# A change to a kernel

A Trainium2 kernel in Tile. Each change is traced through the code before it is run; then its result is given, and at the end why.

## The inputs

From the reference program:

~~~python
D_MODEL = 1024
BATCH = 1
SEQ = 256
DEPTH = 2
D_MIX = D_MODEL
HEAD_DIM = 64
A_HEADS = 4
A_WIDTH = A_HEADS * HEAD_DIM
A_CHUNK = 128
B_HEADS = 8
B_DK = 64
B_DV = 64
B_WIDTH = B_HEADS * B_DV
B_CONV = 4
B_CHUNK = 64
C_HEADS = 4
C_DK = 32
C_DV = 64
C_KEY = C_HEADS * C_DK
C_WIDTH = C_HEADS * C_DV
C_RANK = 16
C_TAU = 16.0
C_CHUNK = 64
D_FF = 2816
ALPHA = (2.0 * DEPTH) ** 0.25
BETA_INIT = (8.0 * DEPTH) ** -0.25
EPS = 1e-5
SPLITS = (A_WIDTH, A_WIDTH,
          3 * B_WIDTH, B_WIDTH, B_HEADS, B_HEADS,
          C_KEY, C_KEY, C_WIDTH, C_WIDTH, C_RANK)
D_IN = sum(SPLITS)
DEPTH_2 = 1
MIX_WIDTH = D_MODEL
A_WIDTH_2 = MIX_WIDTH // 2
B_WIDTH_2 = MIX_WIDTH - A_WIDTH_2
A_HEADS_2 = A_WIDTH_2 // HEAD_DIM
B_HEADS_2 = B_WIDTH_2 // (2 * HEAD_DIM)
DIL_PATTERNS = ((128, 1), (512, 4), (2048, 16))
BAND_BLOCK = 128
Q_BLOCK = 128
N_EXPERTS = 32
TOP_K = 4
D_FF_2 = D_MODEL
SWIGLU_LIMIT = 7.0
SWIGLU_ALPHA = 1.702
MOE_BLOCK = 128
RMS_EPS = 1e-6
def setup_inputs(seed=0):
    out = dict(first_inputs(seed))
    for name, value in second_inputs(seed + 1).items():
        if name != "x":
            out[name + "_2"] = value
    return out
def setup_inputs(seed=0):
    import zlib
    import numpy as np
    out = dict(_drawn_inputs(seed))
    spreads = {}
    factors = {'sgu_ln_g': 5.6,
     'sgu_ln_b': 8.0,
     'gla_gate_up': 2.705,
     'gla_gate_b': 5.015,
     'gla_norm_g': 2.787,
     'norm1_g_2': 3.433,
     'a_q_norm_g_2': 8.0,
     'a_k_norm_g_2': 8.0,
     'b_q_norm_g_2': 6.852,
     'b_k_norm_g_2': 6.672,
     'lambda_q1_2': 62.232,
     'lambda_k1_2': 200.0,
     'lambda_q2_2': 3.185,
     'diff_norm_g_2': 4.298,
     'b_router_2': 17.279,
     'b_gate_up_2': 38.856,
     'b_down_2': 48.944,
     'norm2_g_2': 2.814}
    for name, (base, spread) in spreads.items():
        noise = np.random.default_rng([zlib.crc32(name.encode()), seed]).standard_normal(out[name].shape)
        drawn = base * np.exp(spread * noise) if base else spread * noise
        out[name] = jnp.asarray(drawn.astype(out[name].dtype))
    for name, factor in factors.items():
        out[name] = (out[name] * factor).astype(out[name].dtype)
    return out
~~~

## The kernel

This version passes the check below. Parts that the changes do not touch are left out, as marked.

~~~python
import itertools
import math
from contextlib import ExitStack
import concourse.bass as bass
import concourse.tile as tile
from concourse import mybir
from concourse._compat import with_exitstack
F32 = mybir.dt.float32
F32R = mybir.dt.float32r
AF = mybir.ActivationFunctionType
OP = mybir.AluOpType
AX = mybir.AxisListType
PSUM = bass.MemoryType.PSUM
P = 128
D = 1024
KD = D // P
T = 256
# ... lines 18 to 21 left out
def drain(steps):
    for _ in steps:
        pass
def v8(x):
    return x.rearrange("p (h i) -> p h i", h=8)
class Kernel:
    def __init__(self, ctx, tc, a, out):
# ... lines 29 to 39 left out
        for name in ("wh", "wl"):
            setattr(self, name, pool(name, 4, reuse_waits="tile"))
# ... lines 42 to 44 left out
    def n(self, s):
        self.uid += 1
        return f"{s}_{self.uid}"
    def bank(self, tag="m"):
# ... lines 49 to 51 left out
    def consts(self):
        nc, c = self.nc, self.const
        with self.tc.tile_pool(name="cscratch", bufs=1) as tmp:
            self.make_consts(tmp)
        self.xn = [self.keep.tile([P, D], F32, name=f"xn{t}") for t in range(2)]
        self.xT = self.xp.tile([P, KD, 2 * T], F32R, tag="xT", name="xT")
    def make_consts(self, tmp):
# ... lines 59 to 61 left out
        self.ident = c.tile([P, P], F32, name="ident")
        nc.vector.tensor_scalar(self.ident, io, 0.0, None, op0=OP.is_equal)
# ... lines 64 to 66 left out
    def mix_consts(self, tmp, io):
        nc, c = self.nc, self.modp
        def iota(shape, pattern, base=0, mult=0, name=None):
# ... lines 70 to 76 left out
        self.same = c.tile([P, P], F32, name="same")
        nc.vector.tensor_scalar(self.same, f64, p64, None, op0=OP.is_equal)
        self.incl = c.tile([P, P], F32, name="incl")
        nc.vector.scalar_tensor_tensor(self.incl, io, 0.0, self.same, op0=OP.is_ge, op1=OP.mult)
        self.after = c.tile([P, P], F32, name="after")
        nc.vector.scalar_tensor_tensor(self.after, io, 0.0, self.same, op0=OP.is_lt, op1=OP.mult)
# ... lines 83 to 96 left out
        self.ms = c.tile([P, 64], F32, name="ms")
        nc.vector.tensor_scalar(self.ms, fi, pm, None, op0=OP.is_gt)
        f16 = iota([P, 8], [[16, 8]], name="f16")
        lo = tmp.tile([P, 8], F32, name="lo16")
        nc.vector.tensor_scalar(lo, f16, pc, None, op0=OP.is_le)
# ... lines 102 to 154 left out
    def row_into(self, r, src, queue=None):
        (queue or self.nc.gpsimd).dma_start(r, bass.AP(tensor=src.tensor, offset=src.offset, ap=[[0, P], [1, src.shape[-1]]]))
    def rows(self, pool, src, width, name, queue=None):
# ... lines 158 to 179 left out
    def to_T(self, src, t, ks=range(KD), psum=None, halves=None):
        nc = self.nc
        ks = list(ks)
        for at in range(0, len(ks), 4):
# ... lines 184 to 211 left out
    def up_pieces(self, w1, w3, c, small=False):
        src = [w[:, c * 256 : (c + 1) * 256].rearrange("(k p) f -> p k f", p=P) for w in (w1, w3)]
# ... lines 214 to 217 left out
    def up_ahead(self, w1, w3, small=False, low=None):
        halves = self.up_pieces(w1, w3, 0, small)
        return halves, (self.split(x, low) for x in halves[0])
    def ffn(self, w1, w3, w2, ln_g, ln_b, defer=2, extra=2, ahead=None, then=None, hook={}, after=None):
# ... lines 222 to 225 left out
        with self.tc.tile_pool(name=self.n("ffn"), bufs=2, reuse_waits="tile") as pool:
            acc = [[self.bank() for _ in range(2)] for _ in range(2)]
            def up(c):
                halves, hl = ahead if c == 0 else (self.up_pieces(w1, w3, c), None)
# ... lines 230 to 258 left out
            def down(c, gT):
                r = self.piece(w2[c * 256 : (c + 1) * 256, :].rearrange("(k p) f -> p k f", p=P))
                late = c >= NCH - defer
                pools = (pool, "dh", 2 * extra), (pool, "dl", 2 * extra)
                for j in range(2):
                    h, l = self.split(r[:, j : j + 1], pools=pools if c >= NCH - extra else None)
                    if late:
                        kept.append((gT, j, h, l))
                    for t in range(1 if late else 2):
                        for q in range(2):
                            products(gT, j, t, q, h, l, c == 0 and j == 0, (c in (0, NCH - 1)) and j == 1)
                        if c == 0 and j == 1:
                            self.residual(acc[t], t, 2.0 * ALPHA)
# ... lines 272 to 302 left out
    def natural_parts(self, srcs, n, q, low=None):
        r = self.raw_half()
        v = r[:, : 4 * n].rearrange("p (k f) -> p k f", k=4)
        at = 0
# ... lines 307 to 360 left out
    def mixing(self, l, ahead, after):
        nc, a, tc = self.nc, self.a, self.tc
        cols = lambda c0, c1: a["w_in"][l][:, c0:c1]
        with tc.tile_pool(name=self.n("mix"), bufs=1, reuse_waits="tile") as mp, tc.tile_pool(name=self.n("md"), bufs=1, space=bass.MemoryType.DRAM) as dp:
# ... lines 365 to 406 left out
            drain(fill)
# ... lines 408 to 415 left out
            def products(ks, t, qs):
                for k in ks:
                    xh, xl = (self.xT[:, k, at + t * P : at + (t + 1) * P] for at in (0, T))
                    for q in qs:
                        h, lo = (x[:, 0, q * 512 : (q + 1) * 512] for x in hl[k - 2])
# ... lines 421 to 446 left out
    def out_gemm(self, acc, w, xT, ks, first, last, scale=None, gain=None):
        nc = self.nc
        for k0 in ks:
# ... lines 450 to 452 left out
            for j in range(2):
                h, lo = self.split(r[:, j : j + 1])
# ... lines 455 to 472 left out
    def gate_out(self, o, gate, heads, dst):
        nc = self.nc
        hv = lambda x: x.rearrange("p (h i) -> p h i", h=heads)
        sq = self.b2("osq")[:, : heads * 64]
# ... lines 477 to 479 left out
        nc.vector.tensor_tensor(sq, o, gate, op=OP.mult)
# ... lines 481 to 574 left out
        S = [None] * 4
# ... lines 576 to 621 left out
    def unit(self, x, bias):
        nc = self.nc
        sq = self.b4("sq").rearrange("p (b i) -> p b i", b=4)
# ... lines 625 to 649 left out
    def ada(self, r, pool):
# ... lines 651 to 655 left out
        src = a["b_ada_2"]
        nc.gpsimd.dma_start(br, bass.AP(tensor=src.tensor, offset=src.offset + r * 2048, ap=[[512, 4], [0, 32], [1, 512]]))
        acc = pool.tile([P, 4, 512], F32, tag="ada", name=self.n("ada"))
# ... lines 659 to 688 left out
    def mod_out(self):
        self.mods = self.ctx.enter_context(self.tc.tile_pool(name="mods", bufs=1, space=bass.MemoryType.DRAM)).tile([3, 4, 512], F32, name="mods")
# ... lines 691 to 693 left out
    def mod_row(self, r, ix):
        src = self.mods[ix // 2, 2 * (ix % 2) : 2 * (ix % 2) + 2].rearrange("a f -> (a f)")
# ... lines 696 to 716 left out
        for at, val in ((2.0, math.log(2.0)), (3.0, math.log(1.5))):
# ... lines 718 to 723 left out
    def mod_norm(self, t, src, A, B, h, sq, halves=None):
        nc = self.nc
        ss = self.sp.tile([P, 1], F32, tag="mn_s", name=self.n("mn_s"), bufs=2)
        nc.scalar.activation(sq, src, AF.Square, accum_out=ss)
        r = self.rstd(self.sp, ss, 1e-6, scale=1.0 / D)
        hs = [slice(q * 512, (q + 1) * 512) for q in range(2)]
        for s in hs:
            nc.vector.tensor_tensor(h[:, s], src[:, s], A[:, s], op=OP.mult)
        for s in hs:
            nc.vector.scalar_tensor_tensor(h[:, s], h[:, s], r, B[:, s], op0=OP.mult, op1=OP.add)
        self.to_T(h, t, halves=halves)
    def attention_loads(self, ap):
        nc, a = self.nc, self.a
        gt = ap.tile([P, P], F32, name="gt")
        nc.gpsimd.memset(gt, 0.0)
        for i, name in enumerate(("a_q_norm_g_2", "a_k_norm_g_2", "b_q_norm_g_2", "b_k_norm_g_2")):
            for c in range(2):
                nc.sync.dma_start(gt[i : i + 1, c * 64 : c * 64 + 64], a[name])
        lq = ap.tile([P, 4, 64], F32, name="lq")
        for i, name in enumerate(("lambda_q1_2", "lambda_k1_2", "lambda_q2_2", "lambda_k2_2")):
            self.row_into(lq[:, i], a[name][0], nc.sync)
        dg = self.rows(ap, a["diff_norm_g_2"][0], 128, "dg", nc.sync)
        self.att_par = gt, lq, dg
    def route_loads(self, pool, scratch):
        nc, a = self.nc, self.a
        wr = scratch.tile([P, KD, 32], F32, name="wr")
        nc.gpsimd.dma_start(wr, a["w_router_2"][0].rearrange("(k p) e -> p k e", p=P))
        br = self.rows(pool, a["b_router_2"][0], 32, "br")
        w = pool.tile([P, KD, 2, 32], F32R, name="wrs")
        nc.scalar.activation(w[:, :, 0], wr, AF.Copy)
        nc.vector.tensor_tensor(w[:, :, 1], wr, w[:, :, 0].bitcast(F32), op=OP.subtract)
        self.route_par = br, w.rearrange("p k s e -> p k (s e)")
    def attention(self, after_norm, scratch, ob, ahead):
        nc, a = self.nc, self.a
        with self.tc.tile_pool(name="att", bufs=1, reuse_waits="tile") as ap:
            gt, lq, dg = self.att_par
            s01, s23, x2 = self.slot(), self.slot(), self.slot([P, KD, 2 * T], F32R)
# ... lines 761 to 778 left out
            nc.tensor.transpose(b[:, :P], gt, self.ident)
# ... lines 780 to 788 left out
            nc.vector.scalar_tensor_tensor(nlam, ls[:, 1:2], -0.2, ls[:, 0:1], op0=OP.add, op1=OP.subtract)
            nc.vector.tensor_scalar(dg, dg, 0.8, None, op0=OP.mult)
            def qk(i, w, col):
                out = qkT[i]
                sq = square(squares[i] if i in squares else scratch())
                nc.scalar.activation(sq, w, AF.Square)
                ss = ap.tile([P, 16], F32, tag="qss", name=self.n("qss"), bufs=2)
                nc.vector.tensor_reduce(ss, sq.rearrange("p t (h i) -> p (t h) i", h=8), AX.X, OP.add)
                r = self.rstd_wide(ap, ss, 1e-6, 1.0 / 64)
                nc.vector.tensor_tensor(sq.rearrange("p t (h i) -> p (t h) i", h=8), w.rearrange("p t (h i) -> p (t h) i", h=8),
                                        r[:, :, None].to_broadcast([P, 16, 64]), op=OP.mult)
                def turn():
                    for t in range(2):
                        b = self.bank()
                        for p in range(4):
                            nc.tensor.transpose(b[:, p * P : (p + 1) * P], sq[:, t, p * P : (p + 1) * P], self.ident)
                        nc.scalar.activation(out[:, :, t * P : (t + 1) * P], b.rearrange("p (a i) -> p a i", a=4), AF.Copy, scale=gcol[:, col : col + 1])
                return out, turn
            def values(i, v):
                w = self.natural([cols(i)], 512)
                for t in range(2):
                    nc.scalar.activation(v[t], w[:, t], AF.Copy)
                return v
            parts = ((0, slice(0, P)), (1, slice(P, 384)))
            def scores(q, k, rows, p, bias):
# ... lines 814 to 817 left out
                probs.append(s)
# ... lines 819 to 827 left out
            def transposed(s):
                b = self.bank()
                for i in range(3):
                    nc.tensor.transpose(b[:, i * P : (i + 1) * P], s[:, i * P : (i + 1) * P], self.ident)
                eT = ap.tile([P, 384], F32, tag="eT", name=self.n("eT"), bufs=3)
                nc.scalar.activation(eT, b[:, :384], AF.Copy)
                return eT
            kept = {}
            def a_scores(p):
                for hd in (2 * p, 2 * p + 1):
                    s, den = scores(qa, ka, slice(hd % 2 * 64, hd % 2 * 64 + 64), p, self.biasA[:, hd])
                    for t, cs in parts:
                        nc.vector.tensor_scalar(s[:, cs], s[:, cs], den[:, t : t + 1], None, op0=OP.mult)
                    kept[hd] = s
            def a_values(p):
                eT = [transposed(kept[2 * p + c]) for c in range(2)]
                o = self.bank()
                for c in range(2):
                    r, hd = slice(c * 64, c * 64 + 64), 2 * p + c
# ... lines 847 to 849 left out
                hi, lo = xk(p)[:, 0:T], xk(p)[:, T:]
                nc.scalar.activation(hi, o[:, :T], AF.Copy)
                nc.vector.tensor_tensor(lo, o[:, :T], hi.bitcast(F32), op=OP.subtract)
            def b_scores(hd):
                s0, d0 = scores(qb, kb, slice(0, 64), hd, self.biasB[:, hd])
                s1, d1 = scores(qb, kb, slice(64, 128), hd, self.biasB[:, hd])
                nc.vector.tensor_scalar(d1, d1, nlam, None, op0=OP.mult)
                for t, cs in parts:
                    nc.vector.tensor_scalar(s0[:, cs], s0[:, cs], d0[:, t : t + 1], None, op0=OP.mult)
                    nc.vector.scalar_tensor_tensor(s0[:, cs], s1[:, cs], d1[:, t : t + 1], s0[:, cs], op0=OP.mult, op1=OP.add)
                kept[hd] = s0
            def b_values(hd):
# ... lines 862 to 867 left out
                oc = slice(hd * P, (hd + 1) * P)
# ... lines 869 to 874 left out
            def b_turn(t):
                b = self.bank()
                for k in range(4):
                    nc.tensor.transpose(b[:, k * P : (k + 1) * P], ob[t][:, k * P : (k + 1) * P], self.ident)
                v = b.rearrange("p (k i) -> p k i", k=4)
                hi = xT2[4][:, :, t * P : (t + 1) * P]
                nc.scalar.activation(hi, v, AF.Copy)
                nc.vector.tensor_tensor(xT2[4][:, :, T + t * P : T + (t + 1) * P], v, hi.bitcast(F32), op=OP.subtract)
            def at(*steps):
                stages.append(lambda: [f(*x) for f, *x in steps])
            qb, turn = qk(3, w3, 2)
            at(), at((turn,))
            w4 = self.natural([cols(4)], 512)
            self.rows2 = after_norm()
            gain2 = self.gain_rows(self.rows2[0], "norm2_g_2", scratch())
            next(gain2)
            kb, turn = qk(4, w4, 3)
            at(), at((turn,))
            next(gain2)
            values(5, vb)
            at((b_scores, 0)), at((b_scores, 1))
            w0 = self.natural([cols(0)], 512)
            qa, turn = qk(0, w0, 0)
            at((b_values, 0), (b_scores, 2)), at((turn,), (b_values, 1))
            w1 = self.natural([cols(1)], 512)
            ka, turn = qk(1, w1, 1)
            at((b_scores, 3), (b_values, 2)), at((turn,))
# ... lines 902 to 908 left out
            acc = [self.wide() for _ in range(2)]
            at((a_scores, 1)), at((a_values, 0)), at((a_scores, 2)), at((a_values, 1), (a_scores, 3))
            at((a_values, 2)), at((a_values, 3))
            drain(self.out_gemm(acc, a["w_out_2"][0], xk, (4, 6, 0), True, False, 1.0, g1))
            r = self.scaled(self.piece(a["w_out_2"][0][2 * P : 4 * P, :].rearrange("(k p) f -> p k f", p=P)), g1)
            hl = [self.split(r[:, j : j + 1]) for j in range(2)]
            for t in range(2):
                for q in range(2):
                    for k in (2, 3):
                        xh, xl = (xk(k)[:, o + t * P : o + (t + 1) * P] for o in (0, T))
                        h, lo = (x[:, 0, q * 512 : (q + 1) * 512] for x in hl[k - 2])
                        for x, w, stop in ((xh, h, False), (xh, lo, False), (xl, h, k == 3)):
                            nc.tensor.matmul(acc[t][:, q], x, w, start=False, stop=stop, skip_group_check=True)
        return acc
    def moe_consts(self):
        nc, c = self.nc, self.const
        self.i64 = c.tile([P, 64], F32, name="i64")
        nc.gpsimd.iota(self.i64, pattern=[[1, 64]], base=0, channel_multiplier=0, allow_small_or_imprecise_dtypes=True)
        self.before = c.tile([P, P], F32, name="before")
        nc.vector.tensor_tensor(self.before, self.causal, self.ident, op=OP.subtract)
        self.ones = c.tile([P, P], F32, name="ones")
        nc.vector.memset(self.ones, 1.0)
        self.eye32 = c.tile([P, 32], F32, name="eye32")
        nc.vector.tensor_reduce(self.eye32, self.ident.rearrange("p (j e) -> p e j", j=4), AX.X, OP.add)
    def route(self, mp, acc, rb):
        nc, a = self.nc, self.a
        E = 32
        br, wr = self.route_par
        x3 = self.raw2.tile([P, KD, 2 * T], F32R, tag="raw2", name=self.n("xT3"))
        halves = [x3[:, 0:4], x3[:, 4:8]]
        self.prefetch(5)
        self.moe_tiles()
        b = self.bank()
# ... lines 942 to 948 stand in the diff
                nc.tensor.matmul(c, wr[:, k], x, start=(k == 0), stop=(k == KD - 1))
            lt = mp.tile([64, 2 * P], F32, name=self.n("lT"))
# ... lines 951 to 956 stand in the diff
        ix = mp.tile([P, 2, 8], mybir.dt.uint32, name="ix")
        for t in range(2):
            nc.vector.tensor_tensor(lg[:, t], w[:, t], br, op=OP.add)
            nc.vector.max(top[:, t], lg[:, t])
            nc.vector.max_index(ix[:, t], top[:, t], lg[:, t])
        ixf = mp.tile([P, 2, 8], F32, name="ixf")
        nc.vector.tensor_copy(ixf, ix)
        one, mask = self.one, self.mask
        wide = lambda x: x.to_broadcast([P, 2, 4, E])
        nc.vector.tensor_tensor(one, wide(self.i64[:, None, None, :E]), wide(ixf[:, :, 0:4, None]), op=OP.is_equal)
        nc.vector.tensor_reduce(mask, one.rearrange("p t j e -> p t e j"), AX.X, OP.add)
        b = self.bank()
        nc.tensor.matmul(b[:, 0:E], self.before, mask[:, 0], start=True, stop=True)
        nc.tensor.matmul(b[:, E : 2 * E], self.before, mask[:, 1], start=True, stop=False)
        nc.tensor.matmul(b[:, E : 2 * E], self.ones, mask[:, 0], start=False, stop=True)
        pv = self.place
        nc.vector.scalar_tensor_tensor(pv, b[:, : 2 * E].rearrange("p (t e) -> p t e", t=2), 1.0, mask, op0=OP.add, op1=OP.mult)
        nc.vector.tensor_scalar(pv, pv, -1.0, None, op0=OP.add)
    def gates(self):
        nc, mo, top, one, mask, E = self.nc, self.sp, self.top, self.one, self.mask, 32
        neg = mo.tile([P, 2], F32, name="neg")
        nc.vector.tensor_scalar(neg, top[:, :, 0], -1.0, None, op0=OP.mult)
        ex, den = mo.tile([P, 2, 4], F32, name="ex"), mo.tile([P, 2], F32, name="den")
# ... lines 980 to 982 left out
        nc.vector.tensor_tensor(ex, ex, den[:, :, None].to_broadcast([P, 2, 4]), op=OP.mult)
        nc.vector.tensor_tensor(one, one, ex[:, :, :, None].to_broadcast([P, 2, 4, E]), op=OP.mult)
        nc.vector.tensor_reduce(self.gate, one.rearrange("p t j e -> p t e j"), AX.X, OP.add)
# ... lines 986 to 988 left out
        cnt = mo.tile([P, E + 1], F32, name="cnt")
        nc.vector.tensor_copy(cnt[:, :E], c)
        nc.vector.tensor_reduce(cnt[:, E:], cnt[:, :E], AX.X, OP.max)
        self.cnt = mo.tile([P, E + 1], mybir.dt.int32, name="cnti")
        nc.vector.tensor_copy(self.cnt, cnt)
    def moe_order(self):
        for e in range(33):
            if e < 32:
                yield from ((self.gu_piece(e, i), (0, 2)) for i in range(4))
            if e:
                yield from ((self.dn_piece(e - 1, q), (0, 2, 3, 4) if e == 32 and q else (0, 4)) for q in range(2))
    def gu_piece(self, e, i):
        x = self.a["w_gate_up_2"][0]
        if isinstance(e, int):
            return x[e][i * 256 : (i + 1) * 256, :].rearrange("(p j) f -> p j f", j=2)
        return x[bass.ds(e, 1), i * 256 : (i + 1) * 256, :].rearrange("o (p j) f -> p (o j) f", j=2)
# ... lines 1005 to 1009 left out
    def slot(self, shape=(P, 4096), dtype=F32):
        return self.slotp.tile(list(shape), dtype, tag="slot", name=self.n("slot"))
    def moe_slots(self):
        self.turn = itertools.count()
        while True:
            for name in ("rawE", "xp", "slotp", "raw", "slotp", "raw", "raw2", "slotp", "raw2"):
                if name == "raw":
                    yield self.raw_pair()
                else:
                    tag = {"xp": "xT", "slotp": "slot"}.get(name, name)
                    yield getattr(self, name).tile([P, 4096], F32, tag=tag, name=self.n("rawm"))
    def prefetch(self, n, queue=None):
        for _ in range(n):
            (src, cuts), r = next(self.order), next(self.slots)
            v = r.rearrange("p (k f) -> p k f", k=src.shape[1])
            for k0, k1 in itertools.pairwise(cuts):
                (queue or self.nc.sync).dma_start(v[:, k0:k1], src[:, k0:k1])
            self.ready.append(v)
    def moe_piece(self, src):
        if src is not None:
            v = self.raw_pair().rearrange("p (k f) -> p k f", k=src.shape[1])
            self.nc.sync.dma_start(v, src)
            return v
        if not self.ready:
            self.prefetch(1)
        return self.ready.pop(0)
# ... lines 1036 to 1061 stand in the diff
                j = slice(32 * (2 * b + c), 32 * (2 * b + c) + 32)
                nc.tensor.matmul(gu[c * 64 : c * 64 + 64, b], sel[j], self.bgu[j], start=True, stop=False)
        for i in range(4):
            r = self.moe_piece(src(i))
            for j in range(2):
                k = 2 * i + j
# ... lines 1068 to 1074 stand in the diff
        nc.scalar.activation(s, g, AF.Sigmoid, scale=1.702)
        nc.vector.tensor_scalar(u, gu[:, 1], 7.0, -7.0, op0=OP.min, op1=OP.max)
        nc.vector.scalar_tensor_tensor(u, u, 1.0, g, op0=OP.add, op1=OP.mult)
        nc.vector.tensor_tensor(u, u, s, op=OP.mult)
    def act_T(self, td):
        av = self.mu.rearrange("p (m s) -> p s m", s=4)
        for s in range(4):
            self.nc.tensor.transpose(td[:, s * P : (s + 1) * P], av[:, s], self.ident)
# ... lines 1083 to 1113 stand in the diff
            for c in range(2):
                cs = slice(c * 512, (c + 1) * 512)
                if c:
                    nc.scalar.activation(self.xn[t][:, cs], acc[t][c], AF.Copy)
                else:
                    nc.vector.tensor_copy(self.xn[t][:, cs], acc[t][c])
                nc.sync.dma_start(self.out[0, t * P : (t + 1) * P, cs], self.xn[t][:, cs])
    def overflow(self, acc):
        nc, tc, a, mo = self.nc, self.tc, self.a, self.mo2
        most = nc.values_load(self.cnt[0:1, 32:33], min_val=0, max_val=T)
        with tc.If(most > 64):
            with tc.For_i(0, 32, 1) as e:
                have = nc.values_load(self.cnt[0:1, bass.ds(e, 1)], min_val=0, max_val=T)
                def part(r):
                    sel = mo.tile([P, 64], F32, tag="osel", name=self.n("osel"))
                    nc.vector.tensor_copy(sel, self.eye32[:, bass.ds(e, 1)].to_broadcast([P, 64]))
                    pl = mo.tile([P, 2, 1], F32, tag="opl", name=self.n("opl"))
                    gt = mo.tile([P, 2, 1], F32, tag="ogt", name=self.n("ogt"))
# ... lines 1132 to 1146 stand in the diff
                with tc.If(have > 128):
                    part(2)
                    part(3)
# ... lines 1150 to 1221 stand in the diff
        self.moe_consts()
        self.load_x()
        ffn = lambda l, i, ln, **k: self.ffn(a[f"ffn{i}_w1"][l], a[f"ffn{i}_w3"][l], a[f"ffn{i}_w2"][l], a[f"ln{ln}_g"][l], a[f"ln{ln}_b"][l], ahead=self.ahead, **k)
        to_ffn = lambda l, i: lambda: self.up_ahead(a[f"ffn{i}_w1"][l], a[f"ffn{i}_w3"][l], low=nc.gpsimd)
        columns = lambda srcs, n: lambda: (None, (x for q in range(2) for x in self.natural_parts(srcs, n, q, nc.gpsimd)))
        def with_ada(r, f, *x, loads=lambda: None, **k):
            with tc.tile_pool(name=self.n("ada"), bufs=1, reuse_waits="tile") as pool:
                steps = self.ada(r, pool)
                f(*x, hook={c: lambda c=c: (next(steps, None), c == 1 and loads()) for c in range(11)}, **k)
        self.ahead = None
        for l in range(2):
            with tc.tile_pool(name=self.n("par"), bufs=1) as pool:
                w = a["w_in"][l]
                with_ada(2 * l, ffn, l, 1, 1, loads=lambda: self.mixing_loads(l, pool), after=columns([w[:, 2560:2832], w[:, 3344:3360]], 288))
# ... lines 1236 to 1241 left out
        rb = self.dense.enter_context(tc.tile_pool(name="rowp", bufs=1, side="right", reuse_waits="tile"))
        rows = lambda *ixs: [self.mod_row(rb.tile([P, D], F32, tag=f"row{i}", name=f"row{ix}"), ix) for i, ix in enumerate(ixs)]
        rows1 = rows(1, 0)
        h = [rb.tile([P, D], F32, tag=f"h{t}", name=f"h{t}") for t in range(2)]
        with tc.tile_pool(name="bias", bufs=1, side="right", reuse_waits="tile") as bp:
            scratch = lambda: bp.tile([P, D], F32, tag="sq", name=self.n("sq"))
            self.route_loads(rb, bp)
            self.attention_loads(bp)
            gain1 = self.gain_rows(rows1[0], "norm1_g_2", scratch())
            next(gain1)
            ffn(1, 2, 3, defer=2, extra=1, after=columns([a["w_in_2"][0][:, 1536:2048]], 512), then=lambda t: self.mod_norm(t, self.xn[t], *rows1, h[t], scratch()),
                hook={3: lambda: self.second_consts(bp), 5: lambda: next(gain1)})
# ... lines 1254 to 1256 left out
        with tc.tile_pool(name="route", bufs=1, reuse_waits="tile") as rt:
            self.route(rt, acc, rb)
        self.dense.close()
        self.prefetch(1)
        with tc.tile_pool(name="mo2", bufs=1, side="right", reuse_waits="tile") as self.mo2:
            self.moe()
class Gdn:
    def __init__(self, kernel):
        self.k, self.nc, self.mp, self.dp = kernel, kernel.nc, kernel.mp, kernel.dp
        self.b2, self.b4, self.bank, self.held = kernel.b2, kernel.b4, kernel.bank, kernel.held
    def gates(self, n1, dtb, nega):
# ... lines 1268 to 1276 left out
        nc.vector.scalar_tensor_tensor(lb, xg[:, :, 0:8], 0.0, e[:, :, 0:8], op0=OP.min, op1=OP.subtract)
# ... lines 1278 to 1284 left out
        for t in range(2):
            for c, lhs in enumerate((k.incl, k.after, k.half[:, 0], k.half[:, 1])):
# ... lines 1287 to 1292 left out
        for t in range(2):
# ... lines 1294 to 1300 left out
            self.Fs.append(v8(self.held("F", "Fs", 4)))
            self.Fi.append(v8(self.held("F", "Fi", 4)))
            nc.gpsimd.tensor_tensor(self.Fs[t], d, bc(k.ms[:, None, :], [P, 8, 64]), op=OP.mult)
            nc.gpsimd.tensor_tensor(self.Fi[t], d, bc(k.mi[:, None, :], [P, 8, 64]), op=OP.mult)
    def pairs(self, A, B, t, out):
        banks = [self.bank()[:, :256].rearrange("p (a i) -> p a i", a=4) for _ in range(2)]
        for p in range(4):
            for c in range(2):
                for h in range(2):
                    r, cs = slice(h * 64, h * 64 + 64), slice(c * 64, c * 64 + 64)
                    self.nc.tensor.matmul(banks[h][cs, p], A[t][r, p, cs], B[t][r, p, cs], start=True, stop=True)
        for h in range(2):
            self.nc.vector.tensor_tensor(out[:, h::2], banks[h], out[:, h::2], op=OP.mult)
    def triangles(self, K):
# ... lines 1315 to 1319 left out
        for t in range(2):
            Bo = self.Bo[t]
            self.pairs(K, K, t, Bo)
            bd = v8(self.b2("bd"))
            nc.vector.tensor_tensor(bd.rearrange("p h (b i) -> p h b i", b=4), Bo.rearrange("p h (b i) -> p h b i", b=4),
                                    bc(self.k.m4[:, None, :, None], [P, 8, 4, 16]), op=OP.mult)
            nc.vector.tensor_reduce(self.Bc[:, t], bd.rearrange("p h (b i) -> p h i b", b=4), AX.X, OP.add)
            nc.scalar.dma_start(self.s1[:, t * P : (t + 1) * P, :].rearrange("h p i -> p h i"), self.Bc[:, t])
            nc.gpsimd.tensor_tensor(Bo, Bo, bd, op=OP.subtract)
    def diagonal(self):
# ... lines 1330 to 1344 left out
        for w, starts in ((4, (0, 8)), (8, (0,))):
            for s in starts:
                first, second = slice(s, s + w), slice(s + w, s + 2 * w)
# ... lines 1348 to 1350 left out
                nc.vector.tensor_tensor(v, row(Q[:, first, first]), col(Bl[:, first, second]), op=OP.mult)
                nc.vector.tensor_reduce(M, v, AX.X, OP.add)
                nc.vector.tensor_tensor(v, row(M), col(Q[:, second, second]), op=OP.mult)
                nc.vector.tensor_reduce(Q[:, first, second], v, AX.X, OP.add, negate=True)
# ... lines 1355 to 1366 left out
    def natural(self, vT):
        nc, k, ea = self.nc, self.k, self.ea
        self.X, self.kd = [], []
        for t in range(2):
            X, kd = v8(self.b4("X")), v8(self.held("kd", "kd", 2))
            b = self.bank()
            for p in range(4):
                nc.tensor.transpose(b[:, p * P : (p + 1) * P], vT[:, p, t * P : (t + 1) * P], k.ident)
            nc.scalar.activation(X[:, :, 0:64], v8(b), AF.Copy)
            b = self.bank()
            for p in range(4):
                nc.tensor.transpose(b[:, p * P : (p + 1) * P], self.K[t][:, p], k.ident)
            nc.vector.tensor_tensor(X[:, :, 64:128], v8(b), bc(ea[:, t, 0, :, None], [P, 8, 64]), op=OP.mult)
            nc.vector.tensor_tensor(kd, v8(b), bc(self.kdf[:, t, :, None], [P, 8, 64]), op=OP.mult)
            self.X.append(X)
            self.kd.append(kd)
    def expand(self, m, t):
        E = self.b4("E").rearrange("p (h i) -> p h i", h=8)
# ... lines 1385 to 1387 left out
    def solve(self, rest):
        nc, X = self.nc, self.X
        NT, z = [], []
        for t in range(2):
            E = self.expand(1, t)
# ... lines 1393 to 1395 left out
            NT.append(v8(self.b4("NT")))
# ... lines 1397 to 1399 left out
            nc.scalar.activation(NT[t][64:128, :, 64:128], v8(b)[64:128], AF.Copy)
            rest()
        for t in range(2):
            z.append(v8(self.b4("z")))
        for step in range(3):
            for t in range(2):
                for q in range(2):
                    b = self.bank()
                    bv = b.rearrange("p (h i) -> p h i", h=4)
                    hs = slice(4 * q, 4 * q + 4)
                    for h in range(4):
                        nc.tensor.matmul(bv[:, h], NT[t][:, 4 * q + h], (z if step else X)[t][:, 4 * q + h], start=True, stop=True)
                    nc.vector.tensor_tensor(z[t][:, hs], X[t][:, hs], bv, op=OP.subtract)
                rest()
        self.Ut, self.WT = [], []
        for t in range(2):
            E = self.expand(0, t)
# ... lines 1417 to 1419 left out
            self.Ut.append(self.held("KQ", "Ut", 4))
            nc.scalar.activation(self.Ut[t], b, AF.Copy)
# ... lines 1422 to 1425 left out
            self.WT.append(self.held("F", "WT", 4).rearrange("p (a i) -> p a i", a=4))
            nc.scalar.activation(self.WT[t], b.rearrange("p (a i) -> p a i", a=4), AF.Copy)
            rest()
    def scan(self, rest):
        nc, mp, ea = self.nc, self.mp, self.ea
        Sbd = [self.b2("Sbd").rearrange("p (a i) -> p a i", a=4) for _ in range(2)]
# ... lines 1432 to 1482 left out
def kernel(**inputs):
# ... lines 1484 to 1495 left out
    for i, (shape, dtype) in enumerate(_OUTS):
        dt = _mybir.dt.from_np(_np.dtype(dtype))
        outs.append(nc.dram_tensor(f"out_{i}_dram", shape, dt, kind="ExternalOutput").ap())
# ... lines 1499 to 1503 left out
~~~

## The check

Each version is built for the chip and then run in the instruction-level simulator with its race detector on. The run must end, and the outputs must be finite and agree with the reference within bounds. A version can fail by a data race, a semaphore race, a deadlock, NaN or inf, wrong values, a read of memory that it has not written, or a refusal by the build. The simulator fills memory that was never written with NaN and refuses most reads of bytes that still belong to an earlier tile. Tile gives a tile its slot at its first write; tiles of one tag take their slots in the order in which the code first writes them, while other ready work may be reordered; a deadlock over slots is found when the kernel is built. The race detector takes semaphore waits and drains, with what follows from them, as order. Queue order serves between TensorE's matmuls and transposes, except in the row-tile case below; on another engine it does not order a compute instruction's write after an earlier compute instruction's read, whatever the distance. It also counts as data races, when nothing orders them, two engines on one PSUM bank and 32-partition quadrant, reads included; two matmuls from different row tiles of one tiling mode into one bank and quadrant; and two Pool instructions in which different Q7 cores both read or both write the same 16 partitions, the cores being counted from each operand's start partition. A wait on an engine's compute instruction covers its earlier compute instructions. Most reads of SBUF or PSUM bytes last written under another tensor's name are refused, padding included.

## Change 1, to the kernel above

~~~diff
--- before.py
+++ after.py
@@ -942,7 +942,8 @@
         w = b[:, : 2 * E].rearrange("p (t e) -> p t e", t=2)
         for t in range(2):
             src = acc[t].rearrange("p a b -> p (a b)")
-            self.mod_norm(t, src, *self.rows2, self.h2[t], rb.tile([P, D], F32, tag=f"h{t}", name=self.n("sq")), halves)
+            h2 = rb.tile([P, D], F32, tag=f"h{t}", name=self.n("h2"))
+            self.mod_norm(t, src, *self.rows2, h2, self.h2[0][t], halves)
             c = self.bank()[0:64, : 2 * P]
             for k in range(KD):
                 x = halves[k // 4].rearrange("p k (s t i) -> p k s t i", s=2, t=2)[:, k % 4, :, t]
@@ -951,6 +952,8 @@
             nc.scalar.activation(lt, c, AF.Copy)
             for s in range(2):
                 nc.tensor.matmul(w[:, t], lt[:, s * P : (s + 1) * P], self.eye32[0:64], start=(s == 0), stop=(s == 1))
+            nc.scalar.activation(self.h2[0][t], h2, AF.Copy)
+            nc.gpsimd.tensor_tensor(self.h2[1][t], h2, self.h2[0][t].bitcast(F32), op=OP.subtract)
             nc.scalar.activation(self.xn[t], src, AF.Copy)
         lg = mp.tile([P, 2, E], F32, name="lgt")
         top = self.top
@@ -1036,26 +1039,17 @@
     def gather(self, place, n):
         for t in range(2):
             self.nc.vector.tensor_tensor(self.oh[:, t, :n], self.i64[:, None, :].to_broadcast([P, n, 64]), place[t][:, :, None].to_broadcast([P, n, 64]), op=OP.is_equal)
-        return self.mo2.tile([P, KD, 4 * 64], F32, tag="XT", name=self.n("XT"), bufs=1), self.oh
-    def tokens(self, XT, lo, hi, k0, w):
+    def tokens(self, lo, hi, k0, w):
         nc = self.nc
         at = self.oh.rearrange("p t e s -> p t (e s)")
         wv = w.rearrange("p a (b c) -> p (a b) c", b=2)[:, :, lo:hi]
         for k in range(4):
             i, j = divmod(k0 + k, 2)
-            for t in range(2):
-                h = self.h2[t].rearrange("p (i m j) -> p i j m", i=4, j=2)[:, i, j]
-                nc.tensor.matmul(wv[:, k], h, at[:, t, lo:hi], start=(t == 0), stop=(t == 1))
-        nc.scalar.activation(XT[:, k0 : k0 + 4, lo:hi], wv, AF.Copy)
-    def gated(self, oh, gate, n):
-        G = []
-        for t in range(2):
-            g = self.mo2.tile([P, 4, 2, 64], F32, tag=f"G{t}", name=self.n("G"), bufs=1)
-            for d in range(2):
-                self.nc.gpsimd.tensor_tensor(g[:, :n, d], oh[:, t, :n], gate[t][:, :, None].to_broadcast([P, n, 64]), op=OP.mult)
-            G.append(g)
-        return G
-    def gate_up(self, gu, src, sel, XT):
+            for n, (x, t) in enumerate(itertools.product(self.h2, range(2))):
+                h = x[t].rearrange("p (i m j) -> p i j m", i=4, j=2)[:, i, j]
+                nc.tensor.matmul(wv[:, k], h, at[:, t, lo:hi], start=(n == 0), stop=(n == 3))
+        nc.scalar.activation(self.XT[:, k0 : k0 + 4, lo:hi], wv, AF.Copy)
+    def gate_up(self, gu, src, sel, e):
         nc = self.nc
         for b in range(2):
             for c in range(2):
@@ -1068,7 +1062,7 @@
                 for b in range(2):
                     for c in range(2):
                         f0 = b * 1024 + c * 512
-                        nc.tensor.matmul(gu[c * 64 : c * 64 + 64, b], XT[:, k], r[:, j, f0 : f0 + 512], start=False, stop=(k == KD - 1))
+                        nc.tensor.matmul(gu[c * 64 : c * 64 + 64, b], self.XT[:, k, e * 64 : e * 64 + 64], r[:, j, f0 : f0 + 512], start=False, stop=(k == KD - 1))
             yield
         g, u, s = self.mg, self.mu, self.ms
         nc.vector.tensor_scalar(g, gu[:, 0], 7.0, None, op0=OP.min)
@@ -1083,31 +1077,59 @@
         self.nc.scalar.activation(self.aT, td.rearrange("p (s c i) -> p s c i", s=4, c=2), AF.Copy)
     def down(self, td, src, sel):
         nc = self.nc
-        for c in range(2):
-            nc.tensor.matmul(td[c * 64 : c * 64 + 64], sel[0:32], self.bd[:, c * 512 : (c + 1) * 512], start=True, stop=False)
         for q in range(2):
             r = self.moe_piece(src(q))
             for s in range(4):
                 for c in range(2):
                     nc.tensor.matmul(td[c * 64 : c * 64 + 64], self.aT[:, s, q], r[:, s, c * 512 : (c + 1) * 512],
-                                     start=False, stop=(q == 1 and s == 3))
-                if s % 2:
+                                     start=(q == 0 and s == 0), stop=(q == 1 and s == 3))
+                if s + 4 * q == 0:
+                    for i in range(4):
+                        c, f0 = i // 2, i % 2 * 256
+                        nc.tensor.matmul(td[c * 64 : c * 64 + 64, f0 : f0 + 256], sel[32 * i : 32 * i + 32], self.bd[32 * i : 32 * i + 32],
+                                         start=False, stop=False)
+                if s % 2 and s + 4 * q < 7:
                     yield
-        nc.vector.tensor_tensor(self.ms, td, self.g2, op=OP.mult)
-    def gates_T(self, tg, G):
-        nc = self.nc
-        for t in range(2):
-            nc.tensor.transpose(tg[:, t * P : (t + 1) * P], G[t].rearrange("p d s -> p (d s)"), self.ident)
-        nc.scalar.activation(self.GT, tg[:, :T], AF.Copy)
+        yield
+    def places_T(self, tg, j, gate):
+        nc = self.nc
+        at = [self.oh[:, t, j].bitcast(F32) for t in range(2)]
+        for t in range(2):
+            for c in range(2):
+                nc.tensor.matmul(tg[c * 64 : c * 64 + 64, t * P : (t + 1) * P], at[t], self.ident, start=True, stop=True)
+        for t in range(2):
+            for c in range(2):
+                nc.tensor.matmul(tg[c * 64 : c * 64 + 64, T : T + 1], at[t], gate[t], start=(t == 0), stop=(t == 1))
+        nc.scalar.activation(self.PT, tg[:, :T], AF.Copy)
+        nc.vector.tensor_copy(self.gs, tg[:, T : T + 1])
     def back(self, acc, first, last):
         nc = self.nc
         for t in range(2):
             for c in range(2):
                 r = slice(c * 64, c * 64 + 64)
-                nc.tensor.matmul(acc[t][c], self.GT[r, t * P : (t + 1) * P], self.ms[r, :], start=first, stop=first or last, skip_group_check=True)
+                nc.tensor.matmul(acc[t][c], self.PT[r, t * P : (t + 1) * P], self.ms[r, :], start=first, stop=first or last, skip_group_check=True)
         if first:
             for t in range(2):
                 self.residual(acc[t], t, 1.0)
+    def finish(self, acc, td):
+        nc = self.nc
+        for q in range(2):
+            fs = slice(q * 256, (q + 1) * 256)
+            nc.vector.scalar_tensor_tensor(self.ms[:, fs], td[:, fs], self.gs, self.g2[:, fs], op0=OP.mult, op1=OP.mult)
+        for q in range(2):
+            fs = slice(q * 256, (q + 1) * 256)
+            for t in range(2):
+                for c in range(2):
+                    r = slice(c * 64, c * 64 + 64)
+                    nc.tensor.matmul(acc[t][c][:, fs], self.PT[r, t * P : (t + 1) * P], self.ms[r, fs], start=False, stop=True, skip_group_check=True)
+            for t in range(2):
+                for c in range(2):
+                    cs = slice(c * 512 + q * 256, c * 512 + q * 256 + 256)
+                    if c:
+                        nc.scalar.activation(self.xn[t][:, cs], acc[t][c][:, fs], AF.Copy)
+                    else:
+                        nc.vector.tensor_copy(self.xn[t][:, cs], acc[t][c][:, fs])
+                    (nc.scalar if c else nc.sync).dma_start(self.out[0, t * P : (t + 1) * P, cs], self.xn[t][:, cs])
     def leave(self, acc):
         nc = self.nc
         for t in range(2):
@@ -1132,15 +1154,15 @@
                     for t in range(2):
                         nc.vector.tensor_scalar(pl[:, t], self.place[:, t, bass.ds(e, 1)], -64.0 * r, None, op0=OP.add)
                         nc.vector.tensor_copy(gt[:, t], self.gate[:, t, bass.ds(e, 1)])
-                    XT, oh = self.gather([pl[:, t] for t in range(2)], 1)
+                    self.gather([pl[:, t] for t in range(2)], 1)
                     gu, td = self.wide(), self.wide()
                     for k0 in (0, 4):
-                        self.tokens(XT, 0, 64, k0, gu)
-                    G = self.gated(oh, [gt[:, t] for t in range(2)], 1)
-                    drain(self.gate_up(gu, lambda i: self.gu_piece(e, i), sel, XT[:, :, :64]))
+                        self.tokens(0, 64, k0, gu)
+                    drain(self.gate_up(gu, lambda i: self.gu_piece(e, i), sel, 0))
                     self.act_T(td[:, 0])
                     drain(self.down(td[:, 1], lambda q: self.dn_piece(e, q), sel))
-                    self.gates_T(td[:, 0], [g[:, 0] for g in G])
+                    self.places_T(td[:, 0], 0, [gt[:, t] for t in range(2)])
+                    nc.vector.scalar_tensor_tensor(self.ms, td[:, 1], self.gs, self.g2, op0=OP.mult, op1=OP.mult)
                     self.back(acc, False, True)
                 with tc.If(have > 64):
                     part(1)
@@ -1150,72 +1172,74 @@
             self.leave(acc)
     def moe_tiles(self):
         nc, a, E = self.nc, self.a, 32
-        H = [self.wh.tile([P, 1024], F32, tag="wh", name=self.n("wh")) for _ in range(4)]
-        L = [self.wl.tile([P, 1024], F32, tag="wl", name=self.n("wl")) for _ in range(4)]
-        self.h2 = H[:2]
-        self.mu = H[2][:, 0:512]
-        self.aT = H[3][:, 0:512].rearrange("p (s c i) -> p s c i", s=4, c=2)
-        self.GT = H[3][:, 512 : 512 + T]
-        self.bgu, self.g2 = L[0][:, 0:512], L[0][:, 512:]
-        self.bd = L[1][0:32, :]
-        self.mg, self.ms = L[2][:, 0:512], L[2][:, 512:]
-        self.oh = L[3][:, 0:512].rearrange("p (t e s) -> p t e s", t=2, e=4)
+        tiles = lambda pool, tag, dtype: [pool.tile([P, 1024], dtype, tag=tag, name=self.n(tag)) for _ in range(2)]
+        self.h2 = tiles(self.wh, "wh", F32R), tiles(self.wl, "wl", F32R)
+        (m, b), (g, x) = tiles(self.wh, "wh", F32), tiles(self.wl, "wl", F32)
+        self.mu = m[:, 0:512]
+        self.aT = m[:, 512:].rearrange("p (s c i) -> p s c i", s=4, c=2)
+        self.bgu, self.g2 = b[:, 0:512], b[:, 512:]
+        self.mg, self.ms = g[:, 0:512], g[:, 512:]
+        self.bd, self.PT = x[:, 0:256], x[:, 256:512]
         at = 512
         for name, shape in (("one", (4, E)), ("mask", (E,)), ("gate", (E,)), ("place", (E,)), ("top", (8,))):
             n = 2 * math.prod(shape)
-            x = L[3][:, at : at + n]
-            setattr(self, name, x.rearrange("p (t j e) -> p t j e", t=2, j=4) if len(shape) == 2 else x.rearrange("p (t e) -> p t e", t=2))
+            v = x[:, at : at + n]
+            setattr(self, name, v.rearrange("p (t j e) -> p t j e", t=2, j=4) if len(shape) == 2 else v.rearrange("p (t e) -> p t e", t=2))
             at += n
         for j in range(4):
             nc.sync.dma_start(self.bgu[32 * j : 32 * j + 32], a["b_gate_up_2"][0][:, j * 512 : (j + 1) * 512])
-        nc.sync.dma_start(self.bd, a["b_down_2"][0])
+        for j in range(4):
+            nc.sync.dma_start(self.bd[32 * j : 32 * j + 32], a["b_down_2"][0][:, j * 256 : (j + 1) * 256])
         for c in range(2):
             g = self.mods[2, 2 + c]
             nc.sync.dma_start(self.g2[c * 64 : c * 64 + 64], bass.AP(tensor=g.tensor, offset=g.offset, ap=[[0, 64], [1, 512]]))
     def moe(self):
+        mo = self.mo2
+        self.XT = mo.tile([P, KD, 4 * 64], F32, name="XT")
+        self.gs = mo.tile([P, 1], F32, name="gs")
+        self.oh = mo.tile([P, 2, 4, 64], F32R, name="oh")
         with self.tc.manual_schedule(engines={mybir.EngineType.PE}):
             acc = self.experts()
-        self.leave(acc)
         self.overflow(acc)
     def experts(self):
         listed = lambda i: None
         sel = lambda e: self.eye32[:, e : e + 1].to_broadcast([P, 64])
         of = lambda x, e: [x[:, t, e : e + 4] for t in range(2)]
         gu, td = self.wide(), self.wide()
-        XT, oh = self.gather(of(self.place, 0), 4)
+        self.gather(of(self.place, 0), 4)
         for k0, w in ((0, gu), (4, td)):
-            self.tokens(XT, 0, 64, k0, w)
-        for e in range(34):
-            if e < 32:
-                up = self.gate_up(gu, listed, sel(e), XT[:, :, (e % 4) * 64 : (e % 4) * 64 + 64])
-                next(up)
+            self.tokens(0, 64, k0, w)
+        for e in range(33):
+            j = (e - 1) % 4
+            up = self.gate_up(gu, listed, sel(e), e % 4) if e < 32 else iter(range(4))
+            next(up)
             if e == 0:
                 self.gates()
             if e == 1:
                 acc = [[self.bank() for _ in range(2)] for _ in range(2)]
             if e > 1:
-                self.back(acc, e == 2, e == 33)
-            if e < 32:
-                next(up)
-            if 0 < e < 33:
-                self.gates_T(td[:, 0], [g[:, (e - 1) % 4] for g in G])
-            if e < 32:
-                drain(up)
-                if e % 4 == 0:
-                    G = self.gated(oh, of(self.gate, e), 4)
+                self.back(acc, e == 2, False)
+            next(up)
+            if e:
+                self.act_T(td[:, 0])
+            next(up)
+            if e:
+                self.places_T(td[:, 0], j, [self.gate[:, t, e - 1 : e] for t in range(2)])
+            drain(up)
             if e == 0:
                 for k0, w in ((0, td), (4, gu)):
-                    self.tokens(XT, 64, 256, k0, w)
-            if 0 < e < 33:
-                more = e % 4 == 3 and e < 31
-                dn = self.down(td[:, 1], listed, sel(e - 1))
-                if more:
-                    XT, oh = self.gather(of(self.place, e + 1), 4)
-                for i, _ in enumerate(dn):
-                    if more and i in (1, 2):
-                        self.tokens(XT, 0, 256, 4 * i - 4, gu)
+                    self.tokens(64, 256, k0, w)
+                continue
+            more = e % 4 == 3 and e < 31
+            dn = self.down(td[:, 1], listed, sel(e - 1))
+            if more:
+                self.gather(of(self.place, e + 1), 4)
+            for i, _ in enumerate(dn):
+                if more and i in (1, 2):
+                    self.tokens(0, 256, 4 * i - 4, gu)
             if e < 32:
-                self.act_T(td[:, 0])
+                self.nc.vector.scalar_tensor_tensor(self.ms, td[:, 1], self.gs, self.g2, op0=OP.mult, op1=OP.mult)
+        self.finish(acc, td[:, 1])
         return acc
     def run(self):
         tc, nc, a, ctx = self.tc, self.nc, self.a, self.ctx
~~~

### Trace

1. Hunks in order.
   - `route`: the norm's `h` becomes a new rb tile, tag `h{t}`. The square scratch becomes `self.h2[0][t]`. A ScalarE copy and a Pool subtract then make a high and a low half.
   - `gather`/`tokens`/`gate_up`: one fixed `self.XT` and one fixed F32R `self.oh`; four F32R matmuls per k; `gated` is gone.
   - `down`: the bias moves after the first products. `bd` is now [128, 256], and the bias is added by four K=32 matmuls into `td[:, 1]`.
   - `places_T`, `finish`: the transposed one-hot goes to `PT`, the per-slot gate to `gs`; the output is written in half columns.
   - `overflow`: uses the new signatures and scales `ms` explicitly.
   - `moe_tiles`, `moe`: new carving of four wh and four wl tiles; mo2 holds XT, gs and oh.
   - `experts`: 33 trips; `act_T` moves to the next trip; `continue` at e=0.

2. Route. `self.h2[0][t]` is first written as the Square's output, and nobody reads the squares. `nc.scalar.activation(self.h2[0][t], h2, AF.Copy)` rewrites all 1024 columns, and the Pool subtract reads SBUF only, so no PSUM operand reaches Pool. `h2` is written by `mod_norm` before both reads. Tile tracks the write-after-write and the read-after-write. Closed by the Copy over the whole tile.

3. Slots. wh has 4 buffers and takes `h2[0]` (2), `m` and `b`; wl takes `h2[1]` (2), `g` and `x`. That is four per tag, as before. Columns of `x`: bd 0:256, PT 256:512, then one 256, mask 64, gate 64, place 64 and top 16, which ends at 976 of 1024. `m`: mu 0:512, aT 512:1024. No overlap and no overrun.

4. Tokens. For k=0, `itertools.product(self.h2, range(2))` gives (hi,0), (hi,1), (lo,0), (lo,1), with start at n=0 and stop at n=3. Both operands are F32R and were written as F32R, `oh` by `is_equal` and `h2` by the Copy and the subtract. `wv` packs two k per bank; the second group's start clears the bits only after the first group is complete, so no partial sum is lost. XT columns 0:64 are written first, and 64:256 at e=0 before expert 1 reads them. Closed.

5. Bias in `down`. Is `td` safe under four row positions? The lines are `c, f0 = i // 2, i % 2 * 256` and `nc.tensor.matmul(td[c * 64 : c * 64 + 64, f0 : f0 + 256], sel[32 * i : 32 * i + 32], self.bd[32 * i : 32 * i + 32], ...)`. The trips are:
   - i=0: operands at partitions 0:32, row tile 0; output partitions 0:64, columns 0:256.
   - i=1: operands at 32:64, row tile 32; output partitions 0:64, columns 256:512.
   - i=2: row tile 64; output 64:128, columns 0:256.
   - i=3: row tile 96; output 64:128, columns 256:512.

   `td` is `td[:, 1]`: 512 fp32, which is 2 KiB, one bank. So i=0 and i=1 write the same bank in quadrants 0 and 1 from two row tiles, and i=2 and i=3 do so in quadrants 2 and 3. All four have K=32 and M=64, one tiling mode.

6. Does anything order i=0 before i=1? They are neighbours in the PE stream with no other engine between them. The Trainium skill's PSUM page says that different row tiles may not access one bank at the same time, that software must synchronise them, and that such pairs raise the collision error even at disjoint columns. Tile gives two TensorE instructions queue order only, and the check excepts row tiles from queue order. The columns 0:256 and 256:512 being disjoint does not help, since the unit is bank and quadrant.

7. Contrast with the bias in `gate_up`, whose row tile is 2*b+c and whose output is `gu[c * 64 : c * 64 + 64, b]`. Row tiles 0, 1, 2 and 3 land in (bank 0, low), (bank 0, high), (bank 1, low) and (bank 1, high), which are four different bank and quadrant sets. The old `down` used only `sel[0:32]`, one row tile. The new `down` has neither protection. The conflict occurs at e=1 and on every later trip.

8. The accumulation itself: the q=0, s=0 products set start over all 512 columns for each c, so the bits are set when the bias arrives with `start=False`. The arithmetic is right; only the concurrency is at fault. Pieces of `bd` also match: quarter i of the columns is c*512+f0 = 256*i.

9. `back` and `finish`: row tile c*64 goes with `acc[t][c]`, so the two row tiles use different banks. `finish` copies `acc[t][c][:, fs]` by ScalarE or VectorE while q=1 matmuls into the same banks follow; Tile tracks same-bank pairs of two engines. Closed.

10. `places_T`: `tg` is `td[:, 0]`. ScalarE reads columns 0:256 and VectorE reads column 256 of the same bank; Tile serialises these as a same-bank pair within one tensor. `oh.T @ ident` gives [64, 128] per c with full K=128, so there are no separate row tiles. Closed.

11. Lifetime of `oh`. At e=3, `more` is true, and `self.gather(of(self.place, e + 1), 4)` rewrites all four columns of `oh` for experts 4 to 7. At e=4, `j = (e - 1) % 4` is 3, and `places_T` reads `self.oh[:, t, 3]` with `self.gate[:, t, 3:4]`. Is that still expert 3? No: it is now expert 7's one-hot. The old code had copied it into `G` first. Experts 3, 7, 11, 15, 19, 23 and 27 are thus scattered to the wrong tokens. Expert 31 escapes because `e < 31` is false. The values stay finite, so this is a second fault, seen only when outputs are compared.

12. `act_T` timing: at e=1 it reads `mu` of expert 0, and `gate_up(e=1)` rewrites `mu` only in `drain(up)` later. At e=32, `up` is `iter(range(4))`: three `next` calls and a drain consume it. `down` yields at s=1 and s=3 of q=0, s=1 of q=1, and at the end: four yields, so tokens at i=1 and 2 run. No cycle appears.

13. Ranking. The row-tile collision of steps 5 and 6 is met at the first `down`, on every schedule. The stale one-hot of step 11 begins at e=4 and shows only in the final comparison. The forecast is a data race through a PSUM bank conflict; if that went unreported, wrong values would follow.

Verdict before the run: it fails with a data race (chance of passing: 3 in 100).

### Result

The version failed with a data race.

~~~text
PsumBankConflict: PSUM bank conflict (core 0): PE WRITE(w_1917_11511) and the earlier PE WRITE(w_1917_11511) both use PSUM bank 7, partitions 0-31, and nothing orders them: the earlier instruction is PE instruction #6648 and engine PE is only synchronized with PE instructions through #6637. PSUM collision: two Tensor Engine matmuls from different row tiles (stationary operands at SBUF partitions 0 and 32, tiling mode 32x64) write the same PSUM bank quadrant (partitions 0-63 and 0-63) without ordering. The PE array runs different row tiles of one tiling mode concurrently; on trn2 this is NRT error 1004 (PSUM_COLLISION) at 4 or more fp32 columns per matmul and silently wrong sums at 1-2 columns.
Prior Instruction I-11703 :  PE Matmult wait:S[DMAHW3_49]>=592 out=[dt.float32@w_1917_11511_set+512:[[1024, 64], [1, 256]]] in=[dt.float32@wl_1896_11386_set:[[1024, 32], [1, 256]], dt.float32@eye32_155_set:[[32, 32], [0, 64]]] start_tensor_calc=False stop_tensor_calc=False tile_size=(32, 64) tile_position=(0, 0) 
Current Instruction I-11704 :  PE Matmult wait:S[DMAHW4_49]>=592 out=[dt.float32@w_1917_11511_set+768:[[1024, 64], [1, 256]]] in=[dt.float32@wl_1896_11386_set+32768:[[1024, 32], [1, 256]], dt.float32@eye32_155_set+1024:[[32, 32], [0, 64]]] start_tensor_calc=False stop_tensor_calc=False tile_size=(32, 64) tile_position=(32, 0) 
~~~

## Trying a fix

Steps 5 and 6: I-11703 and I-11704 are i=0 and i=1, written at +512 and +768 of w_1917_11511, bank 7, from row tiles 0 and 32. Each output half needs one row tile. Step 11's stale one-hot needs saving before `gather`.

~~~diff
--- before.py
+++ after.py
@@ -1085,7 +1085,6 @@
                                      start=(q == 0 and s == 0), stop=(q == 1 and s == 3))
                 if s + 4 * q == 0:
-                    for i in range(4):
-                        c, f0 = i // 2, i % 2 * 256
-                        nc.tensor.matmul(td[c * 64 : c * 64 + 64, f0 : f0 + 256], sel[32 * i : 32 * i + 32], self.bd[32 * i : 32 * i + 32],
+                    for c in range(2):
+                        nc.tensor.matmul(td[c * 64 : c * 64 + 64], sel[32 * c : 32 * c + 32], self.bd[32 * c : 32 * c + 32],
                                          start=False, stop=False)
                 if s % 2 and s + 4 * q < 7:
@@ -1094,5 +1093,5 @@
     def places_T(self, tg, j, gate):
         nc = self.nc
-        at = [self.oh[:, t, j].bitcast(F32) for t in range(2)]
+        at = [self.last[:, t] if j == 3 else self.oh[:, t, j].bitcast(F32) for t in range(2)]
         for t in range(2):
             for c in range(2):
@@ -1180,5 +1179,5 @@
         self.bgu, self.g2 = b[:, 0:512], b[:, 512:]
         self.mg, self.ms = g[:, 0:512], g[:, 512:]
-        self.bd, self.PT = x[:, 0:256], x[:, 256:512]
+        self.bd = x[:, 0:512]
         at = 512
         for name, shape in (("one", (4, E)), ("mask", (E,)), ("gate", (E,)), ("place", (E,)), ("top", (8,))):
@@ -1189,6 +1188,6 @@
         for j in range(4):
             nc.sync.dma_start(self.bgu[32 * j : 32 * j + 32], a["b_gate_up_2"][0][:, j * 512 : (j + 1) * 512])
-        for j in range(4):
-            nc.sync.dma_start(self.bd[32 * j : 32 * j + 32], a["b_down_2"][0][:, j * 256 : (j + 1) * 256])
+        for c in range(2):
+            nc.sync.dma_start(self.bd[32 * c : 32 * c + 32], a["b_down_2"][0][:, c * 512 : (c + 1) * 512])
         for c in range(2):
             g = self.mods[2, 2 + c]
@@ -1199,4 +1198,6 @@
         self.gs = mo.tile([P, 1], F32, name="gs")
         self.oh = mo.tile([P, 2, 4, 64], F32R, name="oh")
+        self.PT = mo.tile([P, T], F32, name="PT")
+        self.last = mo.tile([P, 2, 64], F32, name="last")
         with self.tc.manual_schedule(engines={mybir.EngineType.PE}):
             acc = self.experts()
@@ -1233,4 +1234,6 @@
             more = e % 4 == 3 and e < 31
             dn = self.down(td[:, 1], listed, sel(e - 1))
+            if j == 2:
+                self.nc.vector.tensor_copy(self.last, self.oh[:, :, 3].bitcast(F32))
             if more:
                 self.gather(of(self.place, e + 1), 4)
~~~

Row tile 0 now writes only partitions 0:64 of the bank and row tile 32 only 64:128, so no quadrant is shared. `last` is filled at e=3, 7, up to 31 and read one trip later. The main new space is 1 KiB for `PT` and 512 bytes for `last`; with `oh` that is 3.5 KiB, below the 4 KiB of the two removed G tiles, plus the small `gs`. An unseen later fault is the remaining risk. Chance of passing: 85 in 100.

The patched version passed the check.

The run confirms the patched version as a whole; it was not run on a chip. The patch cures both faults: row tiles 0 and 32 keep to separate quadrants, and `last` keeps the fourth one-hot. It gives up the split of the bias over four row tiles and the narrow `bd`, and each fourth trip gains a copy that the rewrite of `oh` must wait for. The saved one-hot was not tested alone.

## Why change 1 failed

The deciding rule is in the check and on the Trainium skill's PSUM page: two row tiles of one tiling mode may not write one bank and quadrant unless something other than queue order separates them. Before the change, the bias in `down` came from `sel[0:32]` alone, so the bias had no second row tile.

AWS's sentence on that page speaks of the whole bank, which the two row tiles still share; the measured collision is by bank and quadrant. A chip would be harmed by the failing form: the page measured error 1004 at four or more columns.

The trace in hindsight. The forecast was right; steps 5 and 6 decided it. Step 6 misreports the page: "such pairs raise the collision error even at disjoint columns". The page's disjoint-column finding concerns two different engines; for row tiles it states bank and quadrant, with error 1004 at four or more columns. The conclusion stands, since the message shows disjoint columns refused.

The failing run settles steps 5 and 6 for i=0 and i=1 at e=1; the pair i=2 and i=3, and step 7's later trips, follow by the same rule but are not in the message. Step 11's stale one-hot follows from the code, but no run showed it: seven experts, 3 to 27 in steps of 4. The patched version lacks it, because `last` takes a copy before `gather` rewrites `oh`.

To carry over. When matmuls with K of 32 or 64 take operands at different start partitions, list each one's row tile, bank and output quadrants. Two row tiles of one tiling mode may share a bank and quadrant only where something beyond queue order separates the writes; disjoint columns do not.
